# A change to a kernel

A Trainium2 kernel in raw Bass. Each change is traced through the code before it is run; then its result is given, and at the end why.

## The inputs

From the reference program:

~~~python
D_MODEL = 1024
BATCH = 1
SEQ = 512
DEPTH = 1
N_META = 16
CONV_WIDTH = D_MODEL
CONV_KERNEL = 31
RWKV_HEAD = 64
RWKV_HEADS = D_MODEL // RWKV_HEAD
RWKV_WIDTH = RWKV_HEADS * RWKV_HEAD
DECAY_LORA = 64
ICLR_LORA = 64
GATE_LORA = 160
D_FF = 2816
FFN_KERNEL = 3
ALPHA = (2.0 * DEPTH) ** 0.25
BETA = (8.0 * DEPTH) ** -0.25
LN_EPS = 1e-5
GN_EPS = 64e-5
N_RWKV_COLS = 3 * RWKV_WIDTH + DECAY_LORA + ICLR_LORA + GATE_LORA
N_IN = 2 * CONV_WIDTH + N_RWKV_COLS + 2 * D_MODEL
_first_inputs = first_inputs
_narrow_inputs = first_inputs
DEPTH_2 = 2
GRID_W = 64
CTX_LEN = 256
BRANCH_W = 512
NA_HEADS = 8
NA_DH = BRANCH_W // NA_HEADS
NA_WIN_R = 8
NA_WIN_C = 16
DA_HEADS = 4
DA_DH = 64
DA_VD = 2 * DA_DH
DA_QK = DA_HEADS * 2 * DA_DH
GM_GROUPS = 4
GM_CHUNK = 128
GM_GW = BRANCH_W // GM_GROUPS
N_BRANCH = 3
N_EXPERTS = 16
EC_CAPACITY = 2
EXPERT_FF = 1024
Q_BLOCK = 128
ROPE_THETA = 10000.0
ROPE_AXIS = DA_DH // 2
N_MOD = 6
EPS = 1e-6
KV_COLS = sum(KV_SIZES)
def setup_inputs(seed=0):
    out = dict(first_inputs(seed))
    for name, value in second_inputs(seed + 1).items():
        if name != "x":
            out[name + "_2"] = value
    return out
def setup_inputs(seed=0):
    import zlib
    import numpy as np
    out = dict(_drawn_inputs(seed))
    spreads = {}
    factors = {'ctx_2': 4.238,
     'b_ada_2': 6.24,
     'g_norm1_2': 8.0,
     'g_norm2_2': 8.0,
     'na_rpb_2': 8.0,
     'da_lam_q1_2': 8.0,
     'da_lam_k1_2': 8.0,
     'da_lam_q2_2': 8.0,
     'da_lam_k2_2': 39.652,
     'da_subln_g_2': 8.0,
     'gm_ln_g_2': 8.0,
     'gm_ln_b_2': 8.0,
     'gm_b_s_2': 8.0}
    for name, (base, spread) in spreads.items():
        noise = np.random.default_rng([zlib.crc32(name.encode()), seed]).standard_normal(out[name].shape)
        drawn = base * np.exp(spread * noise) if base else spread * noise
        out[name] = jnp.asarray(drawn.astype(out[name].dtype))
    for name, factor in factors.items():
        out[name] = (out[name] * factor).astype(out[name].dtype)
    return out
~~~

## The kernel

This version passes the check below. Parts that the changes do not touch are left out, as marked.

~~~python
from contextlib import ExitStack
import numpy as np
import concourse.bass as bass
from concourse import mybir
F32 = mybir.dt.float32
U32 = mybir.dt.uint32
ALU = mybir.AluOpType
ACT = mybir.ActivationFunctionType
AX = mybir.AxisListType
ds = bass.ds
P = 128
D = 1024
KT = D // P
N_META = 16
SEQ = 512
T1 = N_META + SEQ
C1 = T1 // 2
CONV_K = 31
HEADS = 16
HD = 64
D_FF = 2816
FT = D_FF // P
FFN_K = 3
CH = 64
PADT = CH - N_META
TP = T1 + PADT
NCH = TP // CH
# ... lines 28 to 31 left out
SLOT = 4096
# ... lines 33 to 56 left out
DEPTH2 = 2
CTX = 256
T2 = CTX + SEQ
GRID_W, WIN_R, WIN_C = 64, 8, 16
BW = 512
NA_H, DA_H = 8, 4
N_EXP, EXP_FF = 16, 1024
# ... lines 64 to 68 left out
def constants_two():
    i = np.arange(P)
    rot = np.zeros((P, P))
    first = i[i % 32 < 16]
# ... lines 73 to 88 left out
class Dense:
    def __init__(self, slabs, tps, kt, chunks, dmas=1, cols=None):
        self.slabs, self.tps, self.kt, self.chunks, self.dmas = slabs, tps, kt, chunks, dmas
        self.cols = cols or tps * P
def plan(stages):
    tile, slot, used, last = 0, 0, [0, 0], [0, 0]
    for s in stages.values():
        s.tile0, s.slot0, s.used0, s.last0 = tile, slot, list(used), list(last)
# ... lines 97 to 102 left out
def build(nc, I, out):
    ctx = ExitStack()
    sems = {}
    def S(name):
        if name not in sems:
            sems[name] = nc.alloc_semaphore(name)
        return sems[name]
    A = ctx.enter_context(nc.sbuf_tensor("arena", [P, 53200], F32))
    PS = ctx.enter_context(nc.psum_tensor("psum", [P, 8, BANK], F32))
    def sb(off, n, p0=0, p1=P):
        return A[p0:p1, off:off + n]
    PAR = 0
    IDN, OND, BON, BOM, MSK, LVL = 1024, 1152, 1280, 1408, 1536, 1664
    SCM = LVL + LEVELS * P
    N_CONST = SCM + T1 - IDN
    RING = 2960
    H = RING + 2 * SLOT
    CS = H + KT * T1
    R_, K_, V_ = CS + KT * T1, CS + KT * T1 + KT * TP, CS + KT * T1 + 2 * KT * TP
    A_, B_ = V_ + KT * TP, V_ + 2 * KT * TP
    LO = B_ + KT * TP
    PL = LO + 1600
    BNS = LO + 1680
    TMP = BNS + KT * T1
    assert TMP + 4608 <= 53200
    ident, ones_d, ones_h, mean_h = (sb(o, P) for o in (IDN, OND, BON, BOM))
    slot = [sb(RING + s * SLOT, SLOT) for s in range(2)]
    rows, col, dram_rows = 0, {}, []
    def param(name, ap, n):
        nonlocal rows
        col[name] = PAR + rows
# ... lines 134 to 149 left out
    for l in range(DEPTH2):
        param(f"g_norm1{l}", vec(I["g_norm1_2"][l]), KT)
        param(f"g_norm2{l}", vec(I["g_norm2_2"][l]), KT)
        param(f"b_ada{l}", vec(I["b_ada_2"][l]), 6 * KT)
        param(f"subln{l}", I["da_subln_g_2"][l:l + 1, :], 1)
    param("g_final", vec(I["g_final_2"]), KT)
# ... lines 156 to 162 stand in the diff
    X2 = CS
    HB = X2 + KT * T2
    YA, YB, YC = (HB + KT * T2 + n * 4 * T2 for n in range(3))
    QR, KR, VR = (HB + KT * T2 + (3 + n) * 4 * T2 for n in range(3))
    SCR = VR + 4 * T2
    TAIL = SCR + 6400
# ... lines 169 to 177 stand in the diff
        "glu_a": Dense(2, 4, KT, two), "glu_g": Dense(2, 4, KT, two), "rkv": Dense(6, 4, KT, two),
        "lora": Dense(1, 3, KT, two), "lora_up": Dense(1, 0, 1, two, dmas=2),
        "g_up": Dense(1, 8, 2, two, dmas=2), "gates": Dense(4, 4, KT, two),
        "conv_out": Dense(2, 4, KT, two), "rwkv_out": Dense(2, 4, KT, two), "w_o": Dense(2, 4, KT, two),
        "ffn_up": Dense(11, 4, KT, two, dmas=2), "ffn_down": Dense(8, 1, FT, two),
    }
    everything, xs_only = [(0, T2 // 2), (T2 // 2, T2 // 2)], [(CTX, SEQ)]
# ... lines 185 to 191 stand in the diff
        st[f"va{l}"] = Dense(1, T2 // P, KT, [(0, BW)], cols=BW)
        st[f"qa{l}"] = Dense(1, 4, KT, q)
        st[f"kb{l}"] = Dense(1, 4, KT, everything)
# ... lines 195 to 200 left out
    plan(st)
    FULL0, FREE0 = 16, 2
    def w_slab(s):
# ... lines 204 to 210 stand in the diff
        def one(n, u):
            q = (s.slot0 + u) % 2
            if isinstance(n, int) and n < 2:
                if s.last0[q]:
                    sp.wait_ge(S("acc_full"), FULL0 + s.last0[q])
            else:
# ... lines 217 to 223 stand in the diff
            one(u, u % 2)
        pairs = (n - head) // 2
        if pairs:
            with eng.Fori(1, 1 + pairs) as it:
                for u in range(2):
                    one(it * 2 + u, u)
        if (n - head) % 2:
            one(n - 1, (n - 1) % 2)
    def products(pe, name, rhs, pre=(), width=None, depth=None, beside=None, first=None):
        s = st[name]
        for sem, v in pre:
            pe.wait_ge(sem, v)
        def one(n, u):
            q = (s.slot0 + u) % 2
            w = w_slab(s)(q)
            pe.wait_ge(S(f"w_in{q}"), (n - u) * (8 * s.dmas) + 16 * (s.used0[q] + s.dmas))
            for j in range(s.tps):
                region = (s.tile0 + u * s.tps + j) % 2
                m = width[j] if width else P
                pe.wait_ge(S("acc_free"), n * s.tps + (s.tile0 + j + 1 + (FREE0 - 2)))
                for c, (c0, cn) in enumerate(s.chunks):
                    for k in range(s.kt):
                        kp = depth[k] if depth else P
                        if first and isinstance(n, int) and n == 0 and j == 0 and c == 0:
                            pe.wait_ge(*first(k))
                        mm = pe.matmul(PS[0:m, 2 * region + c, 0:cn], w[0:kp, k, j * P:j * P + m], rhs(k, c0, cn),
                                       start=(k == 0), stop=(k == s.kt - 1))
                mm.then_inc(S("acc_full"), 1)
                if beside:
                    beside(n * s.tps + j)
        loop(pe, s.slabs, one, straight=beside is not None)
    def take(act, name, evac, pre=(), width=None, free=None, after=None, beside=None):
        s = st[name]
        for sem, v in pre:
            act.wait_ge(sem, v)
        def one(n, u):
            if free:
                free(n)
            for j in range(s.tps):
                region = (s.tile0 + u * s.tps + j) % 2
                m = width[j] if width else P
                act.wait_ge(S("acc_full"), n * s.tps + (s.tile0 + j + 1 + FULL0))
                acc = PS[0:m, 2 * region:2 * region + len(s.chunks), 0:s.chunks[0][1]]
                evac(n * s.tps + j, acc, u * s.tps + j).then_inc(S("acc_free"), 1)
                if beside:
                    beside(n * s.tps + j)
            if after:
                after(n, u)
        loop(act, s.slabs, one, straight=beside is not None)
    def taken(name, n=None):
        s = st[name]
        return S("acc_free"), FREE0 + s.tile0 + (s.tile1 - s.tile0 if n is None else n)
    def at(off, n, p0=0, p1=P):
        return A[p0:p1, off:off + n] if isinstance(off, int) else A[p0:p1, ds(off, n)]
    def halves(ap):
        return ap.rearrange("p (c n) -> p c n", c=2)
# ... lines 280 to 284 left out
    def ln_pe(pe, x, t, pre, center=True):
        n = ln_n["pe"]
        ln_n["pe"] += 1
        for sem, v in pre:
            pe.wait_ge(sem, v)
        c = t // 2
        if center:
            for h in range(2):
                for k in range(KT):
                    mm = pe.matmul(PS[:, 4 + h, 0:c], ones_d, at(x(k) + h * c, c), start=(k == 0), stop=(k == KT - 1))
            mm.then_inc(S("ln_sum"), 1)
        else:
            pe.nop().then_inc(S("ln_sum"), 1)
        for k in range(KT):
            pe.wait_ge(S("ln_sq"), n * KT + k + 1)
            for h in range(2):
                mm = pe.matmul(PS[:, 6 + h, 0:c], ones_d, at(LNB[0] + k % 2 * t + h * c, c), start=(k == 0), stop=(k == KT - 1))
            mm.then_inc(S("ln_sq_used"), 1)
    def ln_dve(dve, step, x, xn, t, eps, center=True, pre=()):
        n = ln_n["dve"]
        ln_n["dve"] += 1
        for sem, v in pre:
# ... lines 307 to 316 left out
        nc.vector.tensor_scalar(halves(rstd), stat(6, t), eps, None, ALU.add).then_inc(S("ln_var"), 1)
# ... lines 318 to 321 left out
        for k in range(KT):
            src = xn(k) if center else x(k)
            nc.vector.tensor_tensor(at(xn(k), t), at(src, t), rstd, ALU.mult).then_inc(S("ln_norm"), 1)
    def ln_act(act, x, xn, t, put, per=1, center=True, pre=()):
        n = ln_n["act"]
        ln_n["act"] += 1
        for sem, v in pre:
            act.wait_ge(sem, v)
        for k in range(KT):
# ... lines 331 to 334 left out
            src = xn(k) if center else x(k)
            nc.scalar.activation(at(LNB[0] + k % 2 * t, t), at(src, t), ACT.Square).then_inc(S("ln_sq"), 1)
# ... lines 337 to 345 left out
    total, base = {}, {}
    LNB2 = [SCR + 4096, SCR + 4096 + 2 * T2]
    dve_steps = [0]
    def inc(ins, name, n=1, times=1):
        total[name] = total.get(name, 0) + n * times
        return ins.then_inc(S(name), n)
    def wt(eng, name, v):
        eng.wait_ge(S(name), v + base.get(name, 0))
    def spread(ap, n):
        return ap.rearrange("p (c n) -> p c n", c=n)
    def attention_units(l):
        last = l == DEPTH2 - 1
        q_ctx = [] if last else [0, P]
        na, da = [], []
        for h in range(NA_H):
            p0, i = h % 2 * HD, h // 2
            row = lambda o, c, n: A[p0:p0 + HD, o + i * T2 + c:o + i * T2 + c + n]
            for q in q_ctx + [CTX + n * P for n in range(SEQ // P)]:
                own = q < CTX
                j0 = WIN_R - 1 - 2 * ((q - CTX) // P)
                bias = None if own else (h, j0)
# ... lines 367 to 378 left out
        return na, da
    def counts(units):
        jobs = [(n, kx is not None) for n, u in enumerate(units) for _, _, kx in u["maps"]]
# ... lines 382 to 387 stand in the diff
        base.update(total)
        LNB[:] = LNB2
        q0 = CTX if last else 0
# ... lines 391 to 394 left out
        xk = lambda k: X2 + k * T2
        hb = lambda k: HB + k * T2
        xq = lambda k: X2 + k * T2 + q0
# ... lines 398 to 405 stand in the diff
        assert TAIL + 584 <= 53200
        CELLS = TAIL + 560
        NA_S = lambda j: SCR + 4096 + j % 3 * T2
# ... lines 409 to 418 left out
        XIN, XINC = IB + 1536, IB + 1536 + 8192
        ES = [RING, RING + SLOT] + [HB + n * SLOT for n in range(4)]
        HID = [PGC, H]
        AFF, AFT, WRK, VAL, IDX = H, H + 96, H + 96 + T2, H + 96 + 2 * T2, H + 192 + 2 * T2
        IDF, GTF, COL = H + 288 + 2 * T2, H + 544 + 2 * T2, H + 4160
        ROWS, YCG = COL - 16, HB + SLOT
# ... lines 425 to 429 left out
        def _(sp):
            n_small = 0
            def small(dst, src):
# ... lines 433 to 448 stand in the diff
            small(at(WS, BW).rearrange("p (g q) -> p g q", g=4), I["gm_w_s_2"][l].rearrange("g p q -> p g q"))
            small(A[0:120, RPB:RPB + 31], I["na_rpb_2"][l].rearrange("h r c -> (h r) c"))
            for n, x in enumerate(("q1", "k1", "q2", "k2")):
# ... lines 452 to 458 stand in the diff
                stream(sp, f"branch{b}{l}", lambda n, dst: [(
                    dst.rearrange("p (k n) -> p k n", k=BW // P), view(I["w_branch_2"][l, b]))])
            stream(sp, f"out{l}", cols(view(I["w_out_2"][l]), 0))
            def slab(e, m, half):
                w = I[("w_e1_2", "w_e3_2", "w_e2_2")[m]][l].rearrange("e (k p) n -> p (e k) n", p=P)
                k0 = e * KT + half * 4
                src = w[:, k0:k0 + 4, :] if isinstance(k0, int) else w[:, ds(k0, 4), :]
                n = 2 * m + half
                return sp.dma_start(at(ES[n], SLOT).rearrange("p (k n) -> p k n", k=4), src), f"expert_in{n}"
            sp.wait_ge(S("acc_full"), FULL0 + st[f"out{l}"].tile1)
# ... lines 469 to 480 left out
            with sp.Fori(1, N_EXP) as e:
                for n in range(6):
                    if n < 5:
                        wt(sp, "expert_used", e * 5 + (n - 4))
                    else:
# ... lines 486 to 491 stand in the diff
                    inc(sp.dma_start(out[0, t * P:t * P + P, :], at(HT + t * D, D)), "out_done", 16)
                wt(sp, "out_done", 16 * SEQ // P)
# ... lines 494 to 529 stand in the diff
                q = s.slot0
                w = slot[q].rearrange("p (k n) -> p k n", k=KT)
                pe.wait_ge(S(f"w_in{q}"), 16 * (s.used0[q] + 1))
                for n, t in enumerate(tiles):
                    r = (s.tile0 + n) % 2
                    pe.wait_ge(S("acc_free"), s.tile0 + n + 1 + FREE0 - 2)
                    for k in range(KT):
                        mm = pe.matmul(PS[:, 2 * r, :], at(hb(k) + t * P, P), w[:, k, :], start=(k == 0), stop=(k == KT - 1))
                    mm.then_inc(S("acc_full"), 1)
# ... lines 539 to 542 left out
            for g in range(4):
                tr = pe.transpose(PS[:, 4, g * P:g * P + P], at(WS + g * P, P), ident)
# ... lines 545 to 570 left out
            def attend(units, a, s_at, p_at):
                j, n_u = 0, len(units)
                seq_jobs, seq_units = counts(units)
                for n in range(n_u + 3):
# ... lines 575 to 589 left out
                    if 2 <= n <= n_u + 1:
                        u = units[n - 2]
                        src = s_at((n - 2) * len(u["maps"]))
                        wt(pe, f"{a}_p", n - 1)
                        for t in range(u["nk"]):
                            tr = pe.transpose(PS[:, 4 + t // 4, t % 4 * P:t % 4 * P + P], at(src + t * P, P), ident)
# ... lines 596 to 607 left out
            pe.wait_ge(*taken(f"qa{l}"))
# ... lines 609 to 614 left out
            pe.wait_ge(*taken(f"qb{l}"))
# ... lines 616 to 688 left out
            with pe.Fori(0, N_EXP // 2) as e2:
                for u in range(2):
# ... lines 691 to 696 left out
                    for m in range(2):
                        for half in range(2):
                            n = 2 * m + half
                            w = at(ES[n], SLOT).rearrange("p (k n) -> p k n", k=4)
                            pe.wait_ge(S(f"expert_in{n}"), e * 16 + (16 + base.get(f"expert_in{n}", 0)))
# ... lines 702 to 713 left out
                            mm.then_inc(S("expert_used"), 1)
                    wt(pe, "hid", e + 1)
                    for c in range(4):
                        tr = pe.transpose(PS[:, b, c * P:c * P + P], at(hid + BW + c * P, P), ident)
                    if not last:
                        for c in range(2):
                            tr = pe.transpose(PS[:, b + 1, c * P:c * P + P], at(hid + 2 * BW + CTX + c * P, P), ident)
                    tr.then_inc(S("hid_turned"), 1)
                    wt(pe, "hid_taken", e + 1)
                    for half in range(2):
                        n = 4 + half
                        w = at(ES[n], SLOT).rearrange("p (k n) -> p k n", k=4)
                        pe.wait_ge(S(f"expert_in{n}"), e * 16 + (16 + base.get(f"expert_in{n}", 0)))
# ... lines 727 to 739 left out
                        else:
                            mm.then_inc(S("expert_used"), 1)
# ... lines 742 to 760 left out
            if last:
                ln_pe(pe, xq, nq, [(S("moe_res"), base.get("moe_res", 0) + KT)], center=False)
                pe.wait_ge(*ln_done(n_norm[0] + 2))
                for t in range(SEQ // P):
                    for half in range(2):
                        m = 2 * t + half
                        if m >= 4:
                            wt(pe, "final", m - 3)
                        for k in range(4):
                            tr = pe.transpose(PS[:, m % 4, k * P:k * P + P], at(hq(half * 4 + k) + t * P, P), ident)
# ... lines 771 to 788 stand in the diff
                                               bias=mod(sh, k, v), scale=at(sg + 2 * k + v, 1))
                return ins
            both = [(1, (0, CTX)), (0, (CTX, SEQ))]
            ln_act(act, xk, hb, T2, lambda k: modulated(SG1, 0, k, both), center=False,
                   pre=[(S("mod_ready"), base.get("mod_ready", 0) + 1)])
# ... lines 794 to 869 left out
            for b in range(3):
# ... lines 871 to 873 left out
                take(act, f"gate{b}{l}", lambda i, acc, j: nc.scalar.activation(
                    spread(at(GATE + q0 + i * T2, nq), nqc), acc, ACT.Sigmoid), free=gate_free,
                    beside=None if b else sub_beside)
# ... lines 877 to 881 left out
                    act.wait_ge(S("acc_full"), s.tile0 + i + 1 + FULL0)
# ... lines 883 to 956 left out
            if not last:
                wt(act, "ye", N_EXP + 2)
                wt(act, "ye_made", N_EXP + 2)
                for q in range(4):
                    for c in range(4):
                        src = A[c * 32:c * 32 + 32, XINC:XINC + N_EXP * CTX].rearrange("p (g q s) -> p g q s", q=4, s=CTX)
                        dst = A[q * 32:q * 32 + 32, YCG:YCG + 4 * D].rearrange("p (g c s) -> p g c s", c=4, s=CTX)
                        inc(nc.scalar.activation(dst[:, :, c, :], src[:, :, q, :], ACT.Copy), "yc_stacked")
            if last:
                ln_act(act, xq, hq, nq, lambda k: nc.scalar.activation(at(hq(k), nq), at(hq(k), nq), ACT.Identity,
                                                                       scale=pc("g_final", k)), center=False,
                       pre=[(S("moe_res"), base.get("moe_res", 0) + KT)])
# ... lines 969 to 972 left out
        def _(pool):
# ... lines 974 to 985 left out
            total["xs"] = total.get("xs", 0) + N_EXP
        @block.vector
        def _(dve):
# ... lines 989 to 1006 stand in the diff
                    in1=at(col[f"{g}{l}"], KT).unsqueeze(2).to_broadcast([P, KT, 2]), op0=ALU.add, op1=ALU.mult))
# ... lines 1008 to 1015 stand in the diff
            nt = len(tok)
            stats = at(SCR + 5 * BW, 6 * nt)
            mv = at(GST, 2 * nt).rearrange("p (t s) -> p t s", s=2)
# ... lines 1019 to 1060 left out
            for c4 in range(GRID_W // 4):
                wt(dve, "bias_made", c4 + 1)
                src = PS[:, 4 + c4 % 4, 0:480].rearrange("p (c h r) -> p h r c", c=4, h=NA_H)
# ... lines 1064 to 1073 left out
            def attend(units, a, s_at, p_at, scale, ring):
                n_u, n_m = len(units), len(units[0]["maps"])
                seq_jobs, seq_units = counts(units)
                for n in range(n_u + 2):
                    if n < n_u:
                        u = units[n]
                        for m in range(n_m):
# ... lines 1081 to 1087 left out
                            if u["nk"] > 2:
                                wt(dve, f"{a}_ss{j % 2}", seq_jobs[j])
                                x, acc = at(s_at(j) + CTX, SEQ), PS[:, j % 2 * 2 + 1, :]
# ... lines 1091 to 1261 left out
    hk = lambda k: H + k * T1
    ck = lambda k: CS + k * T1
    AW = CONV_K - 1 + T1
    ak = lambda k: A_ + k * AW
# ... lines 1266 to 1271 stand in the diff
    FREE = RING + (1 - st["lora_up"].slot0) * SLOT
    sig = [(t_[0], t_[1]), (FREE, FREE + T1)]
    kn = FREE + 2 * T1
# ... lines 1275 to 1292 left out
    def _(sp):
        sp.dma_start(A[:, IDN:IDN + N_CONST], I["const1"]).then_inc(S("const_in"), 16)
# ... lines 1295 to 1303 left out
        sp.dma_start(A[0:N_META, XM:XM + D], I["meta_tokens"]).then_inc(S("x_in"), 16)
        sp.dma_start(A[:, XS:XS + 4 * D].rearrange("p (t c) -> p t c", t=4),
                     I["x"][0].rearrange("(t p) c -> p t c", p=P)).then_inc(S("x_in"), 16)
        def slabs(w, first):
            wv = w.rearrange("(k p) n -> p k n", p=P)
            def src(n, dst):
                c0 = n * (4 * P) + first
                ap = wv[:, :, c0:c0 + 4 * P] if isinstance(n, int) else wv[:, :, ds(c0, 4 * P)]
                return [(dst[:, 0:KT * 4 * P].rearrange("p (k n) -> p k n", k=KT), ap)]
            return src
# ... lines 1314 to 1330 stand in the diff
        def ffn_src(n, dst):
# ... lines 1332 to 1342 stand in the diff
            n_dma += (r0 + n - 1) // P - r0 // P + 1
        return 16 * n_dma
    @block.tensor
    def _(pe):
        pe.nop().then_inc(S("acc_full"), FULL0)
        pe.wait_ge(S("const_in"), 16)
        pe.wait_ge(S("rows_in"), count_rows())
        for t in range(n_par):
            tr = pe.transpose(PS[:, t // 4, t % 4 * P:t % 4 * P + P], sb(PST + t * P, P), ident)
        tr.then_inc(S("rows_turned"), 1)
        pe.wait_ge(S("x_in"), 32)
        for k in range(KT):
# ... lines 1355 to 1357 left out
            for t in range(4):
                pe.transpose(PS[:, b, t * P:t * P + P], sb(XS + t * D + k * P, P), ident)
            pe.transpose(PS[:, b + 1, 0:N_META], A[0:N_META, XM + k * P:XM + k * P + P], ident[0:N_META, 0:N_META])\
                .then_inc(S("x_turned"), 1)
# ... lines 1362 to 1370 stand in the diff
        pe.wait_ge(*taken("lora"))
        up = slot[s.slot0]
        def prep_up(i):
# ... lines 1374 to 1485 left out
        products(pe, "conv_out", lambda k, c0, cn: at(CS + k * T1 + c0, cn))
        products(pe, "rwkv_out", lambda k, c0, cn: at(R_ + k * TP + PADT + c0, cn), [(S("gn_o"), KT)])
# ... lines 1488 to 1495 stand in the diff
        act.wait_ge(S("rows_turned"), 1)
        n0 = min(n_par, 4) * P
        nc.scalar.activation(sb(PAR, n0), PS[:, 0, 0:n0], ACT.Copy).then_inc(S("par_act"), 1)
        nc.scalar.activation(sb(PAR + n0, n_par * P - n0), PS[:, 1, 0:n_par * P - n0], ACT.Copy).then_inc(S("par_act"), 1)
        act.wait_ge(S("par_act"), 2)
        act.nop().then_inc(S("par_ready"), 1)
        for k in range(KT):
            b = 2 + k % 2 * 2
            act.wait_ge(S("x_turned"), k + 1)
            nc.scalar.activation(sb(hk(k) + N_META, SEQ), PS[:, b, :], ACT.Copy).then_inc(S("x_taken"), 1)
            nc.scalar.activation(sb(hk(k), N_META), PS[:, b + 1, 0:N_META], ACT.Copy).then_inc(S("x_taken"), 1)
        ln_act(act, hk, hk, T1, lambda k: nc.scalar.activation(
            at(hk(k), T1), at(hk(k), T1), ACT.Identity, bias=pc("ln_in_b", k), scale=pc("ln_in_g", k)))
# ... lines 1509 to 1515 stand in the diff
        act.wait_ge(S("mixed"), 3 * KT + 3)
        nc.scalar.activation(at(LO + 1, T1, 0, HD), at(LO + 1, T1, 0, HD), ACT.Tanh).then_inc(S("lora_act"), 1)
        nc.scalar.activation(at(LO + LW + 1, T1), at(LO + LW + 1, T1), ACT.Sigmoid).then_inc(S("lora_act"), 1)
# ... lines 1519 to 1546 left out
        with act.Fori(0, NCH) as c:
# ... lines 1548 to 1554 left out
            nc.scalar.activation(two_b(sb(W_X, KT * P)), bank2(0), ACT.Copy).then_inc(S("wk_x0_out"), 1)
            for level in range(JOINS):
                for q in range(2):
                    act.wait_ge(S("wk_y"), c * (2 * JOINS) + 2 * level + q + 1)
                    nc.scalar.activation(sb(W_Y + q * BANK, BANK), PS[:, 4 + q, :], ACT.Copy).then_inc(S("wk_y_out"), 1)
# ... lines 1560 to 1567 left out
        def gn_affine(i):
            y = at(R_ + i * TP + PADT, T1)
            act.wait_ge(S("gn_norm"), i + 1)
            nc.scalar.activation(y, y, ACT.Identity, bias=pc("lnx_b", i), scale=pc("lnx_g", i)).then_inc(S("gn_aff"), 1)
        def gn_beside(t):
            i = t // 2
            if t % 2 == 0:
# ... lines 1575 to 1579 left out
                nc.scalar.activation(at(SQ + i % 2 * T1, T1), at(R_ + i * TP + PADT, T1), ACT.Square).then_inc(S("gn_sq"), 1)
# ... lines 1581 to 1587 left out
        take(act, "rwkv_out", lambda i, acc, j: nc.scalar.activation(halves(at(i * T1 + A_, T1)), acc, ACT.Copy),
             pre=[(S("gn_o"), KT)])
        take(act, "w_o", lambda i, acc, j: nc.scalar.activation(halves(at(i * T1 + A_, T1)), acc, ACT.Copy),
             pre=[(S("merged"), KT)])
# ... lines 1592 to 1597 left out
        def ffn_silu(n, u):
            act.wait_ge(S("ffn_conv"), n * 4 + 4)
            v = sb(FC + (u * 4 + 2) * T1, 2 * T1)
            nc.scalar.activation(v, v, ACT.Silu).then_inc(S("ffn_silu"), 1)
        def ffn_after(n, u):
            if not isinstance(n, int) or n >= 1:
                ffn_silu(n - 1, 1 - u)
        act.wait_ge(S("ffn_zero"), 1)
# ... lines 1606 to 1613 stand in the diff
    def _(pool):
        pool.wait_ge(S("x_taken"), 2 * KT)
        pool.wait_ge(S("rows_turned"), 1)
# ... lines 1617 to 1623 left out
        for n in range(3 * KT + 3):
# ... lines 1625 to 1627 left out
            pool.wait_ge(*(taken("rkv", n + 1) if l < 0 else taken("lora", l + 1)))
# ... lines 1629 to 1637 left out
            nc.gpsimd.tensor_tensor(x, x, tmp, ALU.add).then_inc(S("mixed"), 1)
# ... lines 1639 to 1650 left out
            bk_copies(c)
            v_copy(c)
    @block.vector
# ... lines 1654 to 1659 stand in the diff
            dve.wait_ge(*taken("glu_g", k + 1))
            x = at(ak(k) + CONV_K - 1, T1)
            nc.vector.tensor_tensor(x, x, at(B_ + k * T1, T1), ALU.mult).then_inc(S("glu"), 1)
        step.done()
        for k in range(KT):
            dve.wait_ge(S("glu"), k + 1)
            nc.vector.tensor_scalar(at(ck(k), T1), at(ak(k), T1), pc("conv_w", k), pc("conv_dw_b", k), ALU.mult, ALU.add)\
                .then_inc(S("conv"), 1)
        with dve.Fori(1, CONV_K) as j:
            for k in range(KT):
                dve.wait_ge(S("conv"), j * KT + (k + 1 - KT))
                nc.vector.scalar_tensor_tensor(
# ... lines 1672 to 1677 stand in the diff
        V = nc.vector
        T = lambda n: at(t_[n], T1)
        for i in range(KT):
# ... lines 1681 to 1700 left out
            V.tensor_scalar(halves(T(7)), PS[:, 4:6, 0:C1], 1e-24, None, ALU.max).then_inc(S("prep_ssm"), 1)
# ... lines 1702 to 1730 left out
        with dve.Fori(0, NCH) as c:
# ... lines 1732 to 1744 left out
            V.tensor_tensor(xt_m, al_m, lanes(ident, KT), ALU.add).then_inc(S("wk_xt0"), 1)
# ... lines 1746 to 1749 left out
            for level in range(JOINS):
# ... lines 1751 to 1753 left out
                if level == 0:
# ... lines 1755 to 1757 left out
                    V.tensor_tensor(w_v, w_v, PS[:, 2, :], ALU.add).then_inc(S("wk_w_out"), 1)
                    dve.wait_ge(S("wk_x0_out"), c + 1)
                for q in range(2):
# ... lines 1761 to 1765 left out
                    V.tensor_tensor(xt, xt, PS[:, 6 + q, :], ALU.add).then_inc(S("wk_joined"), 1)
# ... lines 1767 to 1775 left out
            last = A[:, PL:PL + KT * NCH].rearrange("p (i c) -> p i c", c=NCH)[:, :, ds(c, 1)]
# ... lines 1777 to 1793 left out
            V.tensor_tensor(y, y, at(A_ + i * T1, T1), ALU.mult).then_inc(S("gn_o"), 1)
# ... lines 1795 to 1810 left out
        ln_dve(dve, step, hk, hk, T1, LN_EPS, pre=[(S("res1"), KT)])
# ... lines 1812 to 1821 left out
                        dve.wait_ge(S("acc_free"), n * 4 + (FREE0 + s_up.tile0 + j + 1))
# ... lines 1823 to 1843 left out
        ln_dve(dve, step, hk, hk, T1, LN_EPS, pre=[(S("res2"), KT)])
# ... lines 1845 to 1872 left out
~~~

## The check

Each version is built for the chip and then run in the instruction-level simulator with its race detector on. The run must end, and the outputs must be finite and agree with the reference within bounds. A version can fail by a data race, a semaphore race, a deadlock, NaN or inf, wrong values, a read of memory that it has not written, or a refusal by the build. The simulator fills memory that was never written with NaN and refuses most reads of bytes that still belong to an earlier tile.

## Change 1, to the kernel above

~~~diff
--- before.py
+++ after.py
@@ -156,7 +156,7 @@
     param("c", vec(I["c_2"][0]), KT)
     param("c_ctx", vec(I["c_ctx_2"]), KT)
     n_par = -(-rows // P)
-    assert rows <= 800
+    assert rows <= 712
     def pc(name, i=0, p1=P):
         c = col[name] + i
         return A[0:p1, c:c + 1]
@@ -169,9 +169,8 @@
     MERGED, GATE, PROD = QR, QR + KT * T2, H
     ROT, O128, BAND, WIN, CNT, TOK = 1280, 1408, 1536, 1664, 1728, 1732
     N_CONST2 = TOK + SEQ - ROT
-    AMT, ASC = TOK + SEQ, TOK + SEQ + 2 * P
-    MOD, SG1, SG2 = PAR + 800, PAR + 896, PAR + 912
-    LAMC, SUBC = PAR + 928, PAR + 930
+    MODS = [PAR + 712, PAR + 808]
+    SG1, SG2, LAMC, SUBC = PAR + 904, PAR + 920, PAR + 936, PAR + 938
     idx_dram = nc.dram_tensor("expert_tokens", (N_EXP, CAP + CAPC), F32, kind="Internal").ap()
     two = [(0, C1), (C1, C1)]
     st = {
@@ -185,7 +184,6 @@
     for l in range(DEPTH2):
         q = everything if l < DEPTH2 - 1 else xs_only
         nt = T2 // P if l < DEPTH2 - 1 else SEQ // P
-        st[f"ada{l}"] = Dense(12, 1, KT, [(0, P)], cols=BW)
         st[f"u{l}"] = Dense(1, 4, KT, q)
         st[f"v{l}"] = Dense(1, nt, KT, [(0, BW)], cols=BW)
         st[f"ka{l}"] = Dense(1, 4, KT, everything)
@@ -204,7 +202,7 @@
         return lambda q: slot[q][:, 0:s.kt * s.cols].rearrange("p (k n) -> p k n", k=s.kt)
     def columns(w, n0, n):
         return w[:, n0 * P:n0 * P + n] if isinstance(n0, int) else w[:, ds(n0 * P, n)]
-    def stream(sp, name, src, pre=()):
+    def stream(sp, name, src, pre=(), beside=None):
         s = st[name]
         for sem, v in pre:
             sp.wait_ge(sem, v)
@@ -217,7 +215,9 @@
                 sp.wait_ge(S("acc_full"), (n - 1) * s.tps + (FULL0 + s.tile0))
             for dst, ap in src(n, slot[q]):
                 sp.dma_start(dst, ap).then_inc(S(f"w_in{q}"), 16)
-        loop(sp, s.slabs, one)
+            if beside:
+                beside(n)
+        loop(sp, s.slabs, one, straight=beside is not None)
     def loop(eng, n, one, straight=False):
         head = n if straight else min(n, 2)
         for u in range(head):
@@ -382,6 +382,15 @@
         seq_jobs = [sum(s for _, s in jobs[j % 2:j + 1:2]) for j in range(len(jobs))]
         seq_units = [sum(u["nk"] > 4 for u in units[:n + 1]) for n in range(len(units))]
         return seq_jobs, seq_units
+    def cols(w, first):
+        return lambda n, dst: [(
+            dst.rearrange("p (k n) -> p k n", k=KT),
+            (w[:, :, n * BW + first:n * BW + first + BW] if isinstance(n, int) else w[:, :, ds(n * BW + first, BW)]))]
+    def view(w):
+        return w.rearrange("(k p) n -> p k n", p=P)
+    def first_slabs(sp, l):
+        for n, c in (("u", 6), ("v", 7)):
+            stream(sp, f"{n}{l}", cols(view(I["w_in_2"][l]), c * BW))
     def layer(l):
         last = l == DEPTH2 - 1
         base.clear()
@@ -398,8 +407,7 @@
         hq = lambda k: HB + k * T2 + q0
         mod = lambda m, k, v: at(MOD + (m * KT + k) * 2 + v, 1)
         mod8 = lambda m: at(MOD + m * KT * 2, KT * 2).rearrange("p (k v) -> p k v", v=2)
-        s_ada = st[f"ada{l}"]
-        mt = [at(AMT + u * P, P) for u in range(2)]
+        MOD = MODS[l]
         GMG, GMB, BSR, WS, WST = SCR, SCR + BW, SCR + 2 * BW, SCR + 3 * BW, SCR + 4 * BW
         RPB, RPT, LAM, LAMS, WR = TAIL, TAIL + 32, TAIL + 160, TAIL + 416, TAIL + 432
         GST = LAMS + 4
@@ -433,16 +441,9 @@
                 nonlocal n_small
                 n_small += 1
                 inc(sp.dma_start(dst, src), "small_in", 16)
-            if l == 0:
-                inc(sp.dma_start(A[:, ROT:ROT + N_CONST2], I["const2"][:, 0:N_CONST2]), "const2_in", 16)
-                inc(sp.dma_start(at(YA, 2 * D).rearrange("p (t c) -> p t c", t=2),
-                                 I["ctx_2"][0].rearrange("(t p) c -> p t c", p=P)), "ctx_in", 16)
-            cols = lambda w, first: (lambda n, dst: [(
-                dst.rearrange("p (k n) -> p k n", k=KT),
-                (w[:, :, n * BW + first:n * BW + first + BW] if isinstance(n, int) else w[:, :, ds(n * BW + first, BW)]))])
-            view = lambda w: w.rearrange("(k p) n -> p k n", p=P)
             over = lambda row: row.partition_broadcast(P)
-            stream(sp, f"ada{l}", cols(view(I["w_ada_2"][l]), 0))
+            if l:
+                wt(sp, "scattered", 0)
             small(at(GMG, BW), over(I["gm_ln_g_2"][l]))
             small(at(GMB, BW), over(I["gm_ln_b_2"][l]))
             small(at(BSR, BW), over(I["gm_b_s_2"][l].rearrange("g p -> (g p)")))
@@ -452,7 +453,7 @@
                 small(at(LAM + n * HD, HD), over(I[f"da_lam_{x}_2"][l]))
             small(at(WR, KT * N_EXP).rearrange("p (k e) -> p k e", k=KT), view(I["w_router_2"][l]))
             w_in = view(I["w_in_2"][l])
-            for n, c in (("u", 6), ("v", 7), ("ka", 0), ("va", 1), ("qa", 4), ("kb", 2), ("vb", 3), ("qb", 5)):
+            for n, c in (("ka", 0), ("va", 1), ("qa", 4), ("kb", 2), ("vb", 3), ("qb", 5)):
                 stream(sp, f"{n}{l}", cols(w_in, c * BW))
             for b in range(3):
                 stream(sp, f"gate{b}{l}", cols(w_in, 8 * BW + b * D))
@@ -486,6 +487,9 @@
                         wt(sp, "ye_made", e + 2)
                     ins, name = slab(e, n // 2, n % 2)
                     ins.then_inc(S(name), 16)
+            if not last:
+                wt(sp, "expert_used", 5 * (N_EXP - 1) + 2)
+                first_slabs(sp, l + 1)
             if last:
                 for t in range(SEQ // P):
                     wt(sp, "final", 2 * t + 2)
@@ -494,36 +498,6 @@
         n_small = 10
         @block.tensor
         def _(pe):
-            if l == 0:
-                wt(pe, "ctx_in", 16)
-                for k in range(KT):
-                    if k >= 2:
-                        wt(pe, "ctx_taken", k - 1)
-                    for t in range(2):
-                        tr = pe.transpose(PS[:, 4 + k % 2, t * P:t * P + P], at(YA + t * D + k * P, P), ident)
-                    inc(tr, "ctx_turned")
-            wt(pe, "ada_c", 2)
-            def ada_turn(n, u):
-                pe.wait_ge(S("acc_free"), n + (FREE0 + s_ada.tile0 + 1))
-                if not isinstance(n, int) or n >= 2:
-                    wt(pe, "ada_mod", n - 1)
-                pe.transpose(PS[:, 4 + u, 0:P], mt[u], ident).then_inc(S("ada_turned"), 1)
-            def ada_one(n, u):
-                q = (s_ada.slot0 + u) % 2
-                r = (s_ada.tile0 + u) % 2
-                w = slot[q].rearrange("p (k n) -> p k n", k=KT)
-                pe.wait_ge(S(f"w_in{q}"), (n - u) * 8 + 16 * (s_ada.used0[q] + 1))
-                pe.wait_ge(S("acc_free"), n + (s_ada.tile0 + 1 + FREE0 - 2))
-                for k in range(KT):
-                    for g in range(4):
-                        mm = pe.matmul(PS[g * 32:g * 32 + 32, 2 * r, 0:P], at(ASC + k * 32, 32), w[:, k, g * P:g * P + P],
-                                       start=(k == 0), stop=(k == KT - 1))
-                mm.then_inc(S("acc_full"), 1)
-                if not isinstance(n, int) or n >= 1:
-                    ada_turn(n - 1, 1 - u)
-            loop(pe, s_ada.slabs, ada_one)
-            ada_turn(s_ada.slabs - 1, (s_ada.slabs - 1) % 2)
-            total["ada_turned"] = total.get("ada_turned", 0) + s_ada.slabs
             rhs = lambda k, c0, cn: at(hb(k) + c0, cn)
             def by_token(name, tiles):
                 s = st[name]
@@ -771,18 +745,6 @@
                         inc(tr, "final_turned")
         @block.scalar
         def _(act):
-            if l == 0:
-                for k in range(KT):
-                    wt(act, "ctx_turned", k + 1)
-                    inc(nc.scalar.activation(at(xk(k), CTX), PS[:, 4 + k % 2, 0:CTX], ACT.Copy), "ctx_taken")
-            sc = at(ASC, KT * 32).rearrange("p (k v) -> p k v", v=32)
-            wt(act, "ada_zero", 1)
-            inc(nc.scalar.activation(sc[:, :, 0], at(col["c"], KT), ACT.Silu), "ada_c")
-            inc(nc.scalar.activation(sc[:, :, 1], at(col["c_ctx"], KT), ACT.Silu), "ada_c")
-            def ada_free(n):
-                if not isinstance(n, int) or n >= 2:
-                    wt(act, "ada_turned", n - 1)
-            take(act, f"ada{l}", lambda i, acc, j: nc.scalar.activation(mt[j], acc[:, 0, :], ACT.Copy), free=ada_free)
             def modulated(sg, sh, k, spans):
                 for v, (c0, cn) in spans:
                     ins = nc.scalar.activation(at(hb(k) + c0, cn), at(hb(k) + c0, cn), ACT.Identity,
@@ -989,18 +951,6 @@
             V = nc.vector
             step = Step(dve, S("dve_step"))
             step.n = dve_steps[0]
-            if l == 0:
-                wt(dve, "const2_in", 16)
-            inc(V.memset(at(ASC, KT * 32), 0.0), "ada_zero")
-            bias = col[f"b_ada{l}"]
-            def ada_one(n, u):
-                wt(dve, "ada_turned", n + 1)
-                V.tensor_tensor(at(n * 8 + MOD, 8).rearrange("p (q v) -> p q v", v=2),
-                                PS[:, 4 + u, 0:P].rearrange("p (q r) -> p q r", r=32)[:, :, 0:2],
-                                at(n * 4 + bias, 4).unsqueeze(2).to_broadcast([P, 4, 2]), ALU.add).then_inc(S("ada_mod"), 1)
-            loop(dve, s_ada.slabs, ada_one)
-            total["ada_mod"] = total.get("ada_mod", 0) + s_ada.slabs
-            wt(dve, "ada_mod", s_ada.slabs)
             for sg, m, g in ((SG1, 1, "g_norm1"), (SG2, 4, "g_norm2")):
                 step(V.scalar_tensor_tensor(
                     out=at(sg, KT * 2).rearrange("p (k v) -> p k v", v=2), in0=mod8(m), scalar=1.0,
@@ -1008,8 +958,6 @@
             lam_init = 0.8 - 0.6 * float(np.exp(-0.3 * l))
             step(V.tensor_scalar(at(SUBC, 1), pc(f"subln{l}"), 1.0 - lam_init, ROOT_SCALE, ALU.mult, ALU.mult))
             step.done()
-            if l == 0:
-                wt(dve, "ctx_taken", KT)
             inc(dve.nop(), "mod_ready")
             ln_dve(dve, step, xk, hb, T2, RMS_EPS, center=False)
             wt(dve, "small_in", 16 * n_small)
@@ -1266,6 +1214,11 @@
     rhs_h = lambda k, c0, cn: at(H + k * T1 + c0, cn)
     XS = R_
     XM = R_ + 4 * D
+    N_ADA = 12 * DEPTH2
+    ADA_W, ASC, AMT = [BNS, B_], TMP + 2688, TMP + 2944
+    mt = [at(AMT + u * P, P) for u in range(2)]
+    RAW = K_ + FT * T1 + 64
+    assert RAW + 2 * D <= B_
     PST = V_
     LW = T1 + 1
     t_ = [TMP + n * T1 for n in range(8)]
@@ -1314,17 +1267,32 @@
         w_in = I["w_in"][0]
         stream(sp, "glu_a", slabs(w_in, 0))
         stream(sp, "glu_g", slabs(w_in, D))
-        stream(sp, "rkv", slabs(w_in, 2 * D))
+        def ada_slab(t):
+            l, n = t // 12, t % 12
+            if t == 1:
+                sp.wait_ge(S("glu"), KT)
+            if t >= 2:
+                sp.wait_ge(S("ada_full"), t - 1)
+            dst, ap = cols(view(I["w_ada_2"][l]), 0)(n, at(ADA_W[t % 2], SLOT))[0]
+            sp.dma_start(dst, ap).then_inc(S(f"ada_in{t % 2}"), 16)
+        def ada_beside(n):
+            for t in range(max(0, 4 * n - 3) if n > 1 else n, 4 * n + 1):
+                ada_slab(t)
+        stream(sp, "rkv", slabs(w_in, 2 * D), beside=ada_beside)
         n_lora = 288
         stream(sp, "lora", lambda n, dst: [(
             dst[:, 0:KT * 384].rearrange("p (k n) -> p k n", k=KT)[:, :, 0:n_lora],
             w_in.rearrange("(k p) n -> p k n", p=P)[:, :, 5 * D:5 * D + n_lora])])
+        for t in range(N_ADA - 3, N_ADA):
+            ada_slab(t)
         stream(sp, "lora_up", lambda n, dst: [(dst[0:HD, 0:D], I["w_decay_up"][0]), (dst[HD:P, 0:D], I["a_up"][0])])
         stream(sp, "g_up", lambda n, dst: [
             (dst[:, 0:D], I["g_up"][0][0:P, :]), (dst[0:32, D:2 * D], I["g_up"][0][P:, :])],
             pre=[(S("prep_done"), KT), (S("wk_state"), NCH + 1), (S("wk_out"), NCH + 1)])
         stream(sp, "gates", slabs(w_in, 2 * D + 3360))
         stream(sp, "conv_out", slabs(I["w_conv_out"][0], 0))
+        sp.wait_ge(S("gn_o"), KT)
+        sp.dma_start(A[:, ROT:ROT + N_CONST2], I["const2"][:, 0:N_CONST2]).then_inc(S("const2_in"), 16)
         stream(sp, "rwkv_out", slabs(I["w_rwkv_out"][0], 0))
         stream(sp, "w_o", slabs(I["w_o"][0], 0))
         up = I["ffn_up"][0].rearrange("(k p) n -> p k n", p=P)
@@ -1332,11 +1300,16 @@
             dst = dst.rearrange("p (k h n) -> p k h n", k=KT, h=2)
             cut = lambda c0: up[:, :, c0:c0 + 2 * P] if isinstance(n, int) else up[:, :, ds(c0, 2 * P)]
             return [(dst[:, :, h, :], cut(n * (2 * P) + h * D_FF)) for h in range(2)]
+        sp.wait_ge(S("res1"), KT)
+        sp.dma_start(at(RAW, 2 * D).rearrange("p (t c) -> p t c", t=2),
+                     I["ctx_2"][0].rearrange("(t p) c -> p t c", p=P)).then_inc(S("ctx_in"), 16)
         stream(sp, "ffn_up", ffn_src)
         down = I["ffn_down"][0].rearrange("(k p) n -> p k n", p=P)
         stream(sp, "ffn_down", lambda n, dst: [(
             dst[:, 0:FT * P].rearrange("p (k n) -> p k n", k=FT),
             down[:, :, n * P:n * P + P] if isinstance(n, int) else down[:, :, ds(n * P, P)])])
+        first_slabs(sp, 0)
+        sp.wait_ge(S("const2_in"), 16)
     def count_rows():
         n_dma = 0
         for r0, ap, n in dram_rows:
@@ -1362,9 +1335,28 @@
         ln_pe(pe, hk, T1, [(S("x_taken"), 2 * KT), (S("par_ready"), 1)])
         products(pe, "glu_a", rhs_h, first=ln_tile(0))
         products(pe, "glu_g", rhs_h)
-        products(pe, "rkv", rhs_h)
+        def ada_turn(t):
+            pe.wait_ge(S("ada_taken"), t + 1)
+            if t >= 2:
+                pe.wait_ge(S("ada_raw"), t - 1)
+            pe.transpose(PS[:, 4 + t % 2, 0:P], mt[t % 2], ident).then_inc(S("ada_turned"), 1)
+        def ada_beside(t):
+            w = at(ADA_W[t % 2], SLOT).rearrange("p (k n) -> p k n", k=KT)
+            pe.wait_ge(S(f"ada_in{t % 2}"), 16 * (t // 2 + 1))
+            if t >= 2:
+                pe.wait_ge(S("ada_taken"), t - 1)
+            for k in range(KT):
+                for g in range(4):
+                    mm = pe.matmul(PS[g * 32:g * 32 + 32, 6 + t % 2, 0:P], at(ASC + k * 32, 32), w[:, k, g * P:g * P + P],
+                                   start=(k == 0), stop=(k == KT - 1))
+            mm.then_inc(S("ada_full"), 1)
+            if t:
+                ada_turn(t - 1)
+        pe.wait_ge(S("ada_c"), 2)
+        products(pe, "rkv", rhs_h, beside=ada_beside)
+        ada_turn(N_ADA - 1)
         products(pe, "lora", rhs_h, width=[P, P, 32])
-        ln_pe(pe, ck, T1, [(S("conv"), KT * CONV_K)])
+        ln_pe(pe, ck, T1, [(S("conv"), KT * CONV_K), (S("ada_raw"), N_ADA)])
         s = st["lora_up"]
         pe.wait_ge(S(f"w_in{s.slot0}"), 16 * (s.used0[s.slot0] + s.dmas))
         pe.wait_ge(S("lora_act"), 3)
@@ -1488,8 +1480,14 @@
         products(pe, "w_o", lambda k, c0, cn: at(B_ + k * T1 + c0, cn), first=lambda k: (S("merged"), k + 1))
         ln_pe(pe, hk, T1, [(S("res1"), KT)])
         products(pe, "ffn_up", rhs_h, first=ln_tile(2))
+        pe.wait_ge(S("ctx_in"), 16)
+        for k in range(KT):
+            for t in range(2):
+                tr = pe.transpose(PS[:, 4 + k // 2, k % 2 * CTX + t * P:k % 2 * CTX + t * P + P],
+                                  at(RAW + t * D + k * P, P), ident)
+            tr.then_inc(S("ctx_turned"), 1)
         products(pe, "ffn_down", lambda k, c0, cn: at(F_ + k * T1 + c0, cn), [(S("ffn_f"), FT)])
-        ln_pe(pe, hk, T1, [(S("res2"), KT)])
+        ln_pe(pe, hk, T1, [(S("res2"), KT), (S("ctx_taken"), KT - 2)])
     @block.scalar
     def _(act):
         act.nop().then_inc(S("acc_free"), FREE0)
@@ -1509,7 +1507,25 @@
         take(act, "glu_a", lambda i, acc, j: nc.scalar.activation(
             halves(at(i * AW + (A_ + CONV_K - 1), T1)), acc, ACT.Copy))
         take(act, "glu_g", lambda i, acc, j: nc.scalar.activation(halves(at(i * T1 + B_, T1)), acc, ACT.Sigmoid))
-        take(act, "rkv", lambda i, acc, j: nc.scalar.activation(halves(at(i * TP + (R_ + PADT), T1)), acc, ACT.Copy))
+        sc = at(ASC, KT * 32).rearrange("p (k v) -> p k v", v=32)
+        act.wait_ge(S("ada_zero"), 1)
+        nc.scalar.activation(sc[:, :, 0], at(col["c"], KT), ACT.Silu).then_inc(S("ada_c"), 1)
+        nc.scalar.activation(sc[:, :, 1], at(col["c_ctx"], KT), ACT.Silu).then_inc(S("ada_c"), 1)
+        def ada_raw(t):
+            act.wait_ge(S("ada_turned"), t + 1)
+            nc.scalar.activation(at(MODS[t // 12] + t % 12 * 8, 8).rearrange("p (q v) -> p q v", v=2),
+                                 PS[:, 4 + t % 2, 0:P].rearrange("p (q r) -> p q r", r=32)[:, :, 0:2], ACT.Copy)\
+                .then_inc(S("ada_raw"), 1)
+        def ada_beside(t):
+            act.wait_ge(S("ada_full"), t + 1)
+            if t >= 2:
+                act.wait_ge(S("ada_turned"), t - 1)
+            nc.scalar.activation(mt[t % 2], PS[:, 6 + t % 2, 0:P], ACT.Copy).then_inc(S("ada_taken"), 1)
+            if t:
+                ada_raw(t - 1)
+        take(act, "rkv", lambda i, acc, j: nc.scalar.activation(halves(at(i * TP + (R_ + PADT), T1)), acc, ACT.Copy),
+             beside=ada_beside)
+        ada_raw(N_ADA - 1)
         lw = [P, P, 32]
         take(act, "lora", lambda i, acc, j: nc.scalar.activation(
             halves(at(LO + j * LW + 1, T1, 0, lw[j])), acc, ACT.Copy), width=lw)
@@ -1606,8 +1622,17 @@
         take(act, "ffn_up", lambda i, acc, j: nc.scalar.activation(
             halves(at(UB + j % 8 * UW + FFN_K - 1, T1)), acc, ACT.Copy), free=ffn_free, after=ffn_after)
         ffn_silu(st["ffn_up"].slabs - 1, 0)
+        def ctx_take(k):
+            act.wait_ge(S("ctx_turned"), k + 1)
+            nc.scalar.activation(at(X2 + k * T2, CTX), PS[:, 4 + k // 2, k % 2 * CTX:k % 2 * CTX + CTX], ACT.Copy)\
+                .then_inc(S("ctx_taken"), 1)
+        for k in range(KT - 2):
+            ctx_take(k)
         take(act, "ffn_down", lambda i, acc, j: nc.scalar.activation(halves(at(i * T1 + UB, T1)), acc, ACT.Copy),
              pre=[(S("ffn_f"), FT)])
+        act.wait_ge(S("res2"), KT)
+        for k in range(KT - 2, KT):
+            ctx_take(k)
         ln_act(act, hk, hk, T1, lambda k: nc.scalar.activation(
             at(X2 + k * T2 + CTX, SEQ), at(hk(k) + N_META, SEQ), ACT.Identity, bias=pc("ln2_b", k), scale=pc("ln2_g", k)))
     @block.gpsimd
@@ -1654,6 +1679,7 @@
     def _(dve):
         step = Step(dve, S("dve_step"))
         nc.vector.memset(sb(PST, n_par * P), 0.0).then_inc(S("rows_zero"), 1)
+        nc.vector.memset(sb(ASC, KT * 32), 0.0).then_inc(S("ada_zero"), 1)
         ln_dve(dve, step, hk, hk, T1, LN_EPS)
         step(nc.vector.memset(A[:, A_:A_ + KT * AW].rearrange("p (i t) -> p i t", t=AW)[:, :, 0:CONV_K - 1], 0.0))
         for k in range(KT):
@@ -1672,6 +1698,10 @@
                     out=at(ck(k), T1), in0=at(j + ak(k), T1), scalar=at(j * KT + (col["conv_w"] + k), 1),
                     in1=at(ck(k), T1), op0=ALU.mult, op1=ALU.add).then_inc(S("conv"), 1)
         ln_dve(dve, step, ck, ck, T1, LN_EPS, pre=[(S("conv"), KT * CONV_K)])
+        dve.wait_ge(S("ada_raw"), N_ADA)
+        for l in range(DEPTH2):
+            m = at(MODS[l], 12 * 8).rearrange("p (n v) -> p n v", v=2)
+            step(nc.vector.tensor_tensor(m, m, at(col[f"b_ada{l}"], 48).unsqueeze(2).to_broadcast([P, 48, 2]), ALU.add))
         dve.wait_ge(S("mixed"), 3 * KT + 3)
         dve.wait_ge(*ln_done(1))
         step(nc.vector.memset(A[:, A_:A_ + 2 * KT * TP].rearrange("p (i t) -> p i t", t=TP)[:, :, 0:PADT], 0.0))
~~~

### Trace

1. Hunks in order.
- The parameter limit goes from 800 to 712. MODS sit at 712 and 808, SG1/SG2/LAMC/SUBC at 904/920/936/938. AMT, ASC and the `ada{l}` stages go.
- `stream` gets `beside`; `cols`, `view` and `first_slabs` are hoisted. `MOD = MODS[l]` is set in the layer.
- Layer SP: const2, ctx and ada loads go; a `scattered` wait for layer 1 and a prefetch of u/v for layer 1 come.
- Layer PE, ACT and DVE lose ctx and ada work.
- Part one gets ADA_W, ASC, AMT and RAW; ada slabs beside `rkv`; const2 after `gn_o`; ctx after `res1`; u/v of layer 0 at the end.
- PE/ACT ada uses banks 4 to 7. Ctx transposes use banks 4 to 7. DVE zeroes ASC and adds the bias.

2. Addresses: H=11152, CS=X2=15376, R_=19600, K_=24208, V_=28816, A_=33424, B_=38032, LO=42640, BNS=44320, TMP=48544. ADA_W[0] is 44320..48416, below TMP. ADA_W[1] is 38032..42128, below LO. ASC is 51232..51488 and AMT 51488..51744. RAW is 35888..37936, and its assert (<= 38032) holds. SUBC=938 is below IDN=1024. `n_par * P` may reach 768 and cover MODS[0] columns at the start, but ACT waits `par_act` 2 long before writing MODS. Whether rows exceed 712 depends on left-out lines 134-149.

3. Does SP deadlock beside `rkv` (6 slabs, 24 tiles, N_ADA=24)? Trips: n=0 gives t=0; n=1 gives 1..4; n=2 gives 5..8; n=5 gives 17..20; 21..23 follow `lora`. t=4 waits `ada_full` 3, that is matmul group 2, beside tile 2 of slab 0. t=8 waits 7, group 6, in slab 1, already loaded. t=20 waits 19, group 18, in slab 4. The lora load needs slab 4's tile 19, whose PE path needs group 18, issued. t=23 waits 22, group 21, in slab 5. Every load is reachable.

4. Does ADA_W[1] overwrite the sigmoid output at B_? `if t == 1: sp.wait_ge(S("glu"), KT)` puts it after the last multiply. The ak rows end at 33424+8*558=37888, below B_. The later memset of A_/B_ follows DVE's `ada_raw` 24.

5. PE/ACT handshake at t=0: PE multiplies into bank 6, ACT copies to mt[0]. At t=1: bank 7, then turn(0) into bank 4 after `ada_taken` 1; ACT raw(0) waits `ada_turned` 1. At t=12: PE waits `ada_taken` 11, so bank 6's group 10 is read; turn(11) waits `ada_taken` 12 and `ada_raw` 10, so bank 5 is free. ACT overwrites mt[0] after `ada_turned` 11, which covers turn(10). ACT's raw(11) needs turn(11), queued after group 12, and no ACT event beyond those already done is needed. The last pair, `ada_turn(23)` and `ada_raw(23)`, ends it. Load counts 16*(t//2+1) allow one outstanding load per parity, because t waits for t-2's use.

6. Banks 4 to 7 against layer norms: the first norm's statistics are consumed before `glu_a`. The second waits `(S("ada_raw"), N_ADA)`, and turn(23) had waited `ada_taken` 24. Closed.

7. Layout: each slab has four groups at partition bases 0/32/64/96. The PSUM page states that clearing is per bank and quadrant, so the four interleaved groups keep separate bits. The transposed columns r=0,1 go to t%12*8+q*2+v. The bias view (48,2) matches. The late-bound `mod` lambdas find local `MOD` before they are called.

8. ASC and AMT lie inside t_[5] and t_[6], used in preparation. Preparation is behind `lora` on ACT/PE and behind `ada_raw` on DVE. The pool's mixing scratch and the LNB addresses are left out, so an overlap there cannot be decided.

9. Const2 covers 1280..2244, over ones_h, mean_h and masks; ident and ones_d end at 1280. The wait `gn_o` KT precedes it, after the last group norm. The wait cannot hold up its own producer: gates and conv_out are streamed earlier, and rwkv_out products need `gn_o` anyway.

10. Ctx DMA to RAW overlaps the A_ rows used by w_o (to 37648), which the residual reads; `res1` KT closes that. The FT*T1 span from K_ ends at 35824, before RAW. F_, UB and FC are defined in left-out lines. The takes of k=0..5 write up to 15376+3840+256=19472, inside CS; k=6,7 start at 19984 and wait `res2`. Whether FC lies in CS is not printed.

11. Do ctx transposes collide with ACT? PE writes k=0 to bank 4 columns 0..255 and increments `ctx_turned` to 1, then writes k=1 to the same bank, columns 256..511, with no wait. ACT's `ctx_take(0)` waits only for 1. No semaphore orders that read against k=1's write; the bytes are disjoint, the bank is not. The Trainium skill on PSUM says such a pair in one bank and quadrant collides if simultaneous. Before the read, ACT must evacuate the last ffn_up tile and run `ffn_silu` for the last slab, which waits `ffn_conv` for four tiles. PE needs only sixteen short transposes, if RAW has landed, and its DMA was issued before ffn_up. Simultaneity is therefore unlikely, but it is not excluded by a wait.

12. Norm three: PE waits `ctx_taken` 6, covering banks 4, 5 and 6. Bank 7 is read by takes 6 and 7 after `res2`. PE first writes bank 7 after `ln_sq`, incremented by an ACT Square queued behind those takes, and the PSUM page calls ACT strict FIFO. No cycle: both sides need only `res2`, which needs ffn_down.

13. Are removed waits needed in layer 0? The former ctx load hit YA 27664..29712 with no wait after ffn_down's last prefetches, inside the span from K_ that appears to hold the FFN result. That is consistent with a join between sections, though the block lines are left out. SP's final `const2_in` wait precedes such a join; ctx and MODS are finished by ACT and DVE.

14. The layer 1 prefetch overwrites ES[0] and ES[1]. Its wait 5*15+2=77 is the second use by the last expert, both halves in those slots. Streams keep the order u, v, ka, so slots and counts agree with `plan`. Removing 12 tiles per layer keeps region parity. `small` loads in layer 1 wait for `scattered`; its producer is unprinted.

15. Weighing: no certain fault appears. The riskiest access is ACT's read of bank 4 beside PE's k=1 transposes, held apart by the `ffn_conv` wait ahead of it in time only; a bank-level ordering check would report it as a data race. After that come the unprinted scratch addresses. The forecast is a pass, with the bank pair as the main doubt.

Verdict before the run: it passes the check (chance of passing: 66 in 100).

### Result

The version failed with a data race.

~~~text
PsumBankConflict: PSUM bank conflict (core 0): Activation READ(psum) and the earlier PE WRITE(psum) both use PSUM bank 4, partitions 0-31, and nothing orders them: the earlier instruction is PE instruction #5258 and engine Activation is only synchronized with PE instructions through #5256.
Prior Instruction I-3748 :  PE Matmult out=[dt.float32@psum_set+2432:[[4096, 128], [1, 128]]] in=[dt.float32@arena_set+1024:[[53200, 128], [1, 128]], dt.float32@arena_set+37040:[[53200, 128], [1, 128]]] start_tensor_calc=True stop_tensor_calc=True is_transpose=True tile_size=(128, 128) tile_position=(0, 0)  update:S[ctx_turned]++1
Current Instruction I-4806 : ACT Activation wait:S[ctx_turned]>=1 out=[dt.float32@arena_set+15376:[[53200, 128], [1, 256]]] in=[dt.float32@psum_set+2048:[[4096, 128], [1, 256]], 0, 1, 0] func=ActivationFunctionType.Copy  update:S[ctx_taken]++1
~~~

## Trying a fix

Step 11 found this. PE #5258 is the second transpose of k=1, writing bank 4 from column 384; `ctx_take(0)` waits only for `ctx_turned` 1, PE #5256. Each take must wait for both tiles of its bank; mending `ctx_take` also covers banks 5 to 7.

~~~diff
--- before.py
+++ after.py
@@ -1624,5 +1624,5 @@
         ffn_silu(st["ffn_up"].slabs - 1, 0)
         def ctx_take(k):
-            act.wait_ge(S("ctx_turned"), k + 1)
+            act.wait_ge(S("ctx_turned"), k // 2 * 2 + 2)
             nc.scalar.activation(at(X2 + k * T2, CTX), PS[:, 4 + k // 2, k % 2 * CTX:k % 2 * CTX + CTX], ACT.Copy)\
                 .then_inc(S("ctx_taken"), 1)
~~~

The takes now wait for 2, 2, 4, 4, 6, 6, 8 and 8, so PE has finished both tiles of a bank before ACT reads it. PE issues all eight increments without waiting for a take, so the counts are reachable and no cycle arises. The remaining doubt is a hidden fault: the early takes write from X2 before the wait for `ffn_f`, and the address of FC is not printed. Other scratch addresses are unprinted too. A pass is more likely. Chance of passing: 73 in 100.

The patched version passed the check.

The pass bears out that the raised counts order all four transposes into a bank before ACT reads it, with no cycle; the patched version was not run on a chip. The patch cures the fault. It gives up the overlap of a bank's even-k read with PE's odd-k transposes, which was the fault; odd takes wait as before. No other printed place needs mending, and the doubt about early takes and FC did not show in this run.

## Why change 1 failed

Two engines in one PSUM bank and quadrant need an order, whatever the columns; the rule comes from the message and from the Trainium skill on PSUM.

The replaced layer-0 code alternated `PS[:, 4 + k % 2, ...]` and made PE wait on `ctx_taken` before it reused a bank.

On a chip the same overlap raises `PSUM_COLLISION` and can corrupt the read. ACT's earlier `ffn_conv` wait makes overlap unlikely in time but does not exclude it (not run).

The trace in hindsight. Step 11 found the exact pair, gave the bank rule and stated that no semaphore orders it. It then discounted the finding because "Simultaneity is therefore unlikely". Likely timing was taken for an order.

Step 15 is false where it says "no certain fault appears". It even named a bank-level check that "would report it as a data race", yet forecast a pass against a race detector that judges ordering. The `ffn_conv` wait it relied on gives no edge in either direction between PE's k=1 transposes and ACT's read.

Step 12's order for bank 7 holds, and so do the slab trips of step 3 and the `expert_used` wait of 77 in step 14.

To carry over. When a change packs two producer steps into one PSUM bank but keeps one semaphore increment per step, check each write against each reader on another engine that touches the same bank and quadrant: either the reader waits for the write, or the write waits for the reader. Disjoint columns or a likely delay do not order the accesses.
